# A change to a kernel

A Trainium2 kernel in Tile. Each change is traced through the code before it is run; then its result is given, and at the end why.

## The inputs

From the reference program:

~~~python
D_MODEL = 1024
BATCH = 1
SEQ = 512
DEPTH = 2
GRID_W = 64
CTX_LEN = 256
D_FF = 2816
GLA_HEADS = 4
GLA_DK = 64
GLA_DV = 128
GLA_QK = GLA_HEADS * GLA_DK
GLA_V = GLA_HEADS * GLA_DV
GLA_RANK = 16
GLA_TAU = 16.0
GLA_CHUNK = 64
MLA_HEADS = 4
MLA_D_NOPE = 128
MLA_D_ROPE = 64
MLA_D_V = 128
MLA_D_CQ = 384
MLA_D_CKV = 128
MLA_SCALE = (MLA_D_NOPE + MLA_D_ROPE) ** -0.5
NA_HEADS = 16
NA_HEAD_DIM = 64
NA_KH = 8
NA_KW = 16
ROPE_BASE = 10000.0
Q_BLOCK = 128
EPS = 1e-6
N_EVEN = (DEPTH + 1) // 2
N_ODD = DEPTH // 2
ALPHA = (2 * DEPTH) ** 0.25
BETA = (8 * DEPTH) ** -0.25
EVEN_SIZES = (GLA_QK, GLA_QK, GLA_V, GLA_V, GLA_RANK, GLA_RANK, MLA_D_CQ, MLA_D_CKV, MLA_D_ROPE)
EVEN_OUT_IN = GLA_V + MLA_HEADS * MLA_D_V
NA_WIDTH = NA_HEADS * NA_HEAD_DIM
kernel_name = 'hybrid_gla_mla_natten_macaron_deepnorm'
_drawn_inputs = setup_inputs
def setup_inputs(seed: int = 0) -> dict:
    key = jax.random.key(seed)
    it = iter(list(jax.random.split(key, 32)))
    nrm = lambda shape, scale: jax.random.normal(next(it), shape, jnp.float32) * scale
    D = D_MODEL
    gate_base = jnp.tile(jnp.concatenate([jnp.zeros((2 * D,), jnp.float32), jnp.ones((D,), jnp.float32)]), 3)
    return {
        'x': nrm((BATCH, SEQ, D), 1.0),
        'c': nrm((BATCH, D), 1.0),
        'ctx': nrm((BATCH, CTX_LEN, D), 1.0),
        'c_ctx': nrm((D,), 1.0),
        'ada_w': nrm((DEPTH, D, 9 * D), 0.5 * D ** -0.5),
        'ada_b': gate_base + nrm((DEPTH, 9 * D), 0.02),
        'ffn1_w_in': nrm((DEPTH, D, 2 * D_FF), D ** -0.5),
        'ffn1_w_out': nrm((DEPTH, D_FF, D), BETA * D_FF ** -0.5),
        'ffn2_w_in': nrm((DEPTH, D, 2 * D_FF), D ** -0.5),
        'ffn2_w_out': nrm((DEPTH, D_FF, D), BETA * D_FF ** -0.5),
        'even_w_in': nrm((N_EVEN, D, sum(EVEN_SIZES)), D ** -0.5),
        'gla_wg2_f': nrm((N_EVEN, GLA_RANK, GLA_QK), GLA_RANK ** -0.5),
        'gla_bg_f': nrm((N_EVEN, GLA_QK), 0.5),
        'gla_wg2_b': nrm((N_EVEN, GLA_RANK, GLA_QK), GLA_RANK ** -0.5),
        'gla_bg_b': nrm((N_EVEN, GLA_QK), 0.5),
        'gla_norm_g': 1.0 + nrm((N_EVEN, GLA_DV), 0.02),
        'mla_q_norm_g': 1.0 + nrm((N_EVEN, MLA_D_CQ), 0.02),
        'mla_kv_norm_g': 1.0 + nrm((N_EVEN, MLA_D_CKV), 0.02),
        'mla_w_uq': nrm((N_EVEN, MLA_D_CQ, MLA_HEADS * (MLA_D_NOPE + MLA_D_ROPE)), MLA_D_CQ ** -0.5),
        'mla_w_ukv': nrm((N_EVEN, MLA_D_CKV, MLA_HEADS * (MLA_D_NOPE + MLA_D_V)), MLA_D_CKV ** -0.5),
        'even_w_out': nrm((N_EVEN, EVEN_OUT_IN, D), BETA * EVEN_OUT_IN ** -0.5),
        'na_w_in': nrm((N_ODD, D, 3 * NA_WIDTH), D ** -0.5),
        'na_rpb': nrm((N_ODD, NA_HEADS, 2 * NA_KH - 1, 2 * NA_KW - 1), 0.5),
        'na_w_out': nrm((N_ODD, NA_WIDTH, D), BETA * NA_WIDTH ** -0.5),
    }
def setup_inputs(seed=0):
    import zlib
    import numpy as np
    out = dict(_drawn_inputs(seed))
    spreads = {}
    factors = {'gla_wg2_f': 2.762,
     'gla_wg2_b': 2.682,
     'gla_norm_g': 8.0,
     'mla_q_norm_g': 8.0,
     'mla_kv_norm_g': 8.0,
     'na_rpb': 4.718}
    for name, (base, spread) in spreads.items():
        noise = np.random.default_rng([zlib.crc32(name.encode()), seed]).standard_normal(out[name].shape)
        drawn = base * np.exp(spread * noise) if base else spread * noise
        out[name] = __import__('jax').numpy.asarray(drawn.astype(out[name].dtype))
    for name, factor in factors.items():
        out[name] = (out[name] * factor).astype(out[name].dtype)
    return out
~~~

## The kernel

This version passes the check below.

~~~python
from contextlib import ExitStack
import numpy as np
import concourse.bass as bass
import concourse.tile as tile
from concourse import mybir
from concourse.masks import make_identity
F32 = mybir.dt.float32
F32R = mybir.dt.float32r
BF16 = mybir.dt.bfloat16
U8 = mybir.dt.uint8
AF = mybir.ActivationFunctionType
ALU = mybir.AluOpType
AX = mybir.AxisListType
D = 1024
S = 512
CTX = 256
GRID_W = 64
ROWS = S // GRID_W
DFF = 2816
NF = DFF // 128
KT = D // 128
ALPHA = 4 ** 0.25
EPS = 1e-6
TAU = 16.0
LEVELS = (64, 32, 16, 8, 4, 2, 1)
LAT = (0, 1, 2, 3)
CTXT = (4, 5)
ALLT = (4, 5, 0, 1, 2, 3)
NEG = -1e30
class Net:
    def __init__(self, tc, a, es):
        self.tc, self.nc, self.a = tc, tc.nc, a
        nc = self.nc
        pool = lambda n, bufs=1, space=None: es.enter_context(
            tc.tile_pool(name=n, bufs=bufs, space=space) if space is not None else tc.tile_pool(name=n, bufs=bufs))
        self.const = pool("const")
        self.small = pool("small", 4)
        self.wp = pool("wp", 3)
        self.xp = pool("xp", 1)
        self.ps = pool("ps", 1, bass.MemoryType.PSUM)
        self.dram = pool("dram", 1, bass.MemoryType.DRAM)
        self.n, self.eo = 0, False
        c = self.const
        self.ident = c.tile([128, 128], F32, name="ident")
        make_identity(nc, self.ident)
        self.neghalf = c.tile([128, 8], F32, name="neghalf")
        nc.vector.memset(self.neghalf, -0.5)
        self.mod = [[c.tile([128, 72], F32, name=f"mod{l}{w}") for w in range(2)] for l in range(2)]
        self.adab = c.tile([128, 144], F32, name="adab")
        nc.scalar.dma_start(self.adab, a["ada_b"])
        scales = self.adab.rearrange("p (l g c k) -> p (l g) c k", l=2, g=3, c=3)[:, :, 1]
        nc.vector.tensor_scalar_add(scales, scales, 1.0)
        self.sil = c.tile([128, 2, 1024], F32, name="sil")
        nc.scalar.dma_start(self.sil, a["cvec"])
        nc.scalar.activation(self.sil, self.sil, AF.Silu)
        self.x = {}
        for i in ALLT:
            src = a["x"][i * 128:(i + 1) * 128] if i < 4 else a["ctx"][(i - 4) * 128:(i - 3) * 128]
            self.x[i] = self.X(name="x")
            nc.gpsimd.dma_start(self.x[i], src)
        self.xd = self.dram.tile([6, 128, 1024], F32, name="xd")
    def loadconst(self):
        nc, a, c = self.nc, self.a, self.const
        ld = lambda n, shape, dt=F32: (lambda t: (nc.scalar.dma_start(t, a[n]), t)[1])(c.tile(shape, dt, name=n))
        self.tri = ld("tri", [128, 256])
        self.swp = ld("swp", [128, 384])
        self.wg = ld("wg", [33, 512])
        self.gn = ld("gn", [128, 128])
        self.qkg = ld("qkg", [128, 4])
        self.mask = c.tile([128, 7, 128], U8, name="mask")
        nc.gpsimd.tensor_copy(self.mask, self.raw(a["mask"], 896)[:, :896].rearrange("p (l t) -> p l t", l=7))
    def nm(self, s):
        self.n += 1
        return f"{s}_{self.n}"
    def T(self, pool, tag, bufs, shape, dt=F32, name=None):
        return pool.tile(list(shape), dt, tag=tag, bufs=bufs, name=self.nm(name or tag))
    def X(self, shape=(128, 1024), dt=F32, name="x"):
        return self.T(self.xp, "X", 6, shape, dt, name)
    def XA(self, shape=(128, 2, 512), dt=F32R, name="xa"):
        return self.T(self.xp, "XA", 8, shape, dt, name)
    def XB(self, shape=(128, 2, 256), dt=F32R, name="xb"):
        return self.T(self.xp, "XB", 8, shape, dt, name)
    def t2(self, shape=(128, 512), dt=F32, name="t2"):
        return self.T(self.xp, "t2", 2, shape, dt, name)
    def MM(self):
        return self.T(self.ps, "mm", 2, [128, 1024])
    def OP(self):
        return self.T(self.ps, "op", 2, [128, 512])
    def OQ(self):
        return self.T(self.ps, "oq", 2, [128, 512])
    def EO(self):
        self.eo = not self.eo
        return self.OP() if self.eo else self.OQ()
    def sm(self, w, name="s"):
        return self.small.tile([128, w], F32, tag=f"{name}{w}", name=self.nm(name))
    def raw(self, src, cols=1024):
        t = self.T(self.wp, "raw", 3, [128, 1024])
        self.nc.sync.dma_start(t[:, :cols], src)
        return t
    def weight(self, src, cols=1024, pool=None, tag="wi", bufs=4):
        t = self.raw(src, cols)
        pool = pool or self.wp
        h = self.T(pool, tag + "H", bufs, [128, 1024], F32R)
        l = self.T(pool, tag + "L", bufs, [128, 1024], F32R)
        self.nc.scalar.copy(h[:, :cols], t[:, :cols])
        self.nc.vector.tensor_sub(l[:, :cols], t[:, :cols], h[:, :cols].bitcast(F32))
        return h, l
    def mm3(self, out, w, x, start, stop):
        mm = self.nc.tensor.matmul
        mm(out, lhsT=w[0], rhs=x[0], start=start, stop=False)
        mm(out, lhsT=w[0], rhs=x[1], start=False, stop=False)
        self.last = mm(out, lhsT=w[1], rhs=x[0], start=False, stop=stop).ins
    def hl(self, h, l, src):
        self.nc.scalar.copy(h, src)
        self.nc.vector.tensor_sub(l, src, h.bitcast(F32))
    def ada(self, l, j, who=(0, 1)):
        nc = self.nc
        t = self.raw(self.a["ada_w"][l, j])
        for w in who:
            junk = self.T(self.small, "junk", 1, [128, 1024], BF16)
            m = self.mod[l][w]
            nc.vector.tensor_tensor_reduce(out=junk, in0=t, in1=self.sil[:, w], scale=1.0,
                                           scalar=self.adab[:, l * 72 + j:l * 72 + j + 1],
                                           op0=ALU.mult, op1=ALU.add, accum_out=m[:, j:j + 1])
            if j in (23, 71):
                nc.vector.tensor_scalar_mul(m[:, j - 7:j + 1], m[:, j - 7:j + 1], 0.5)
    def ada_jobs(self, l, lo, hi):
        for j in range(lo, hi):
            yield (l, j, (0,)) if l == 1 and j >= 40 else (l, j, (0, 1))
    def gate_row(self, l, chunk, w, pool):
        nc = self.nc
        g = self.T(pool, "gate", 2, [128, 1024])
        for half in range(2):
            ps = self.EO()
            cb = self.t2(name="gcb")
            for k in range(4):
                col = chunk * 8 + half * 4 + k
                cbk = cb[:, k * 128:(k + 1) * 128]
                nc.vector.tensor_copy(cbk, self.mod[l][w][:, col:col + 1].to_broadcast([128, 128]))
                nc.tensor.matmul(ps[:, k * 128:(k + 1) * 128], lhsT=cbk, rhs=self.ident, start=True, stop=True)
            nc.scalar.copy(g[:, half * 512:(half + 1) * 512], ps)
        return g
    def layer_norm(self, x):
        nc = self.nc
        st = self.sm(12, "bst").rearrange("p (a b) -> p a b", a=2)
        for h in range(2):
            nc.vector.bn_stats(st[:, h], x[:, h * 512:(h + 1) * 512])
        mv = self.sm(2, "mv")
        nc.vector.bn_aggr(mv, st)
        r = self.rsqrt(mv[:, 1:2], 1.0)
        nb = self.sm(1, "nb")
        nc.vector.tensor_scalar(nb, mv[:, 0:1], r, -1.0, op0=ALU.mult, op1=ALU.mult)
        nc.scalar.activation(x, x, AF.Identity, bias=nb, scale=r)
    def rsqrt(self, v, scale):
        nc = self.nc
        w = v.shape[-1]
        e = self.sm(w, "rse")
        nc.gpsimd.tensor_scalar(e, v, scale, EPS, op0=ALU.mult, op1=ALU.add)
        r = self.sm(w, "rsr")
        nc.gpsimd.tensor_tensor(r, e, self.neghalf[:, :w], op=ALU.pow)
        return r
    def feature_tile(self, src, k, lat, mods=None, perm=False, bank=None):
        nc = self.nc
        tiles = LAT if lat else CTXT
        n = 128 * len(tiles)
        ps = (bank or self.EO)()
        for j, i in enumerate(tiles):
            nc.tensor.transpose(ps[:, j * 128:(j + 1) * 128], src(i), self.ident)
        hl = (self.XA if lat else self.XB)(name="xT")
        if mods is None:
            self.hl(hl[:, 0], hl[:, 1], ps[:, :n])
            return hl
        t = self.t2(name="fmt")[:, :n]
        l, w, sh = mods
        m = self.mod[l][w]
        kw = dict(func=AF.Identity, scale=m[:, (sh + 1) * 8 + k:(sh + 1) * 8 + k + 1],
                  bias=m[:, sh * 8 + k:sh * 8 + k + 1])
        if perm:
            v = ps.rearrange("p (r c) -> p r c", r=ROWS)
            nc.scalar.activation(t[:, 64:].rearrange("p (c r) -> p r c", r=ROWS), v[:, :, :56], **kw)
            nc.scalar.activation(t[:, :64].rearrange("p (c r) -> p r c", r=ROWS), v[:, :, 56:], **kw)
        else:
            nc.scalar.activation(t, ps[:, :n], **kw)
        self.hl(hl[:, 0], hl[:, 1], t)
        return hl
    def feature_major(self, lat, mods, perm=False):
        x = self.x
        return [self.feature_tile(lambda i: x[i][:, k * 128:(k + 1) * 128], k, lat, mods, perm) for k in range(KT)]
    def ffn(self, l, which, with_ctx, jobs=(), first=None):
        with self.tc.tile_pool(name=self.nm("ffn"), bufs=1) as fp:
            self.ffn_body(fp, l, which, with_ctx, list(jobs), first)
    def ffn_body(self, fp, l, which, with_ctx, jobs, first):
        nc, a = self.nc, self.a
        sh = 0 if which == 1 else 6
        win, wout = a[f"ffn{which}_w_in"][l], a[f"ffn{which}_w_out"][l]
        xc, xl = [], []
        tiles = ALLT if with_ctx else LAT
        gates = {}
        groups, f = [], 0
        for g in (2, 2, 3, 3, 3, 3, 3, 3):
            groups.append(list(range(f, f + g)))
            f += g
        hT, wo = {}, {}
        x = self.x
        def feature(k, lat):
            (xl if lat else xc).append(self.feature_tile(lambda i: x[i][:, k * 128:(k + 1) * 128], k, lat, (l, 0 if lat else 1, sh),
                                                           bank=self.OP if with_ctx else None))
        def glu(g, u, n):
            sg = self.T(fp, "sg", 2, [128, 512])[:, :n]
            nc.scalar.activation(sg, g, AF.Silu)
            nc.vector.tensor_mul(sg, u, sg)
            hl = self.T(fp, f"hT{n}", 4, [128, 2, n], F32R)
            self.hl(hl[:, 0], hl[:, 1], sg)
            return hl
        def weights(f):
            w = [self.weight(win[f, hk]) for hk in range(2)]
            return lambda k, gu: [p[:, (k % 4) * 256 + gu * 128:(k % 4) * 256 + gu * 128 + 128] for p in w[k // 4]]
        def part(ws, k, gu, ps, lat, mixed=False):
            n = 512 if lat else 256
            t = (xl if lat else xc)[k]
            self.mm3(ps[:, gu * n:(gu + 1) * n], ws(k, gu), (t[:, 0], t[:, 1]),
                     k == 0 and not (mixed and gu), k == KT - 1 and not (mixed and not gu))
        def act(f, pc, pl):
            hT[f] = {}
            if with_ctx:
                hT[f]["c"] = glu(pc[:, :256], pc[:, 256:], 256)
            hT[f]["l"] = glu(pl[:, :512], pl[:, 512:], 512)
            wo[f] = self.weight(wout[f], 1024, fp, "wo", 3)
        def start(fs):
            ws = [weights(f) for f in fs] if not first else None
            pc = [self.OQ() for f in fs] if with_ctx else [None] * len(fs)
            pl = [self.MM() for f in fs]
            for part_lat in ((None,) if first else (False, True)):
                for k in range(KT):
                    if first:
                        first(k)
                    for lat in (False, True):
                        if (part_lat is None or lat == part_lat) and (lat or with_ctx):
                            feature(k, lat)
                    if ws is None:
                        ws = [weights(f) for f in fs]
                    for lat in (False, True):
                        if (part_lat is None or lat == part_lat) and (lat or with_ctx):
                            for n in range(len(fs)):
                                for gu in range(2):
                                    part(ws[n], k, gu, (pl if lat else pc)[n], lat, not lat)
            for n, f in enumerate(fs):
                act(f, pc[n], pl[n])
            for i in tiles:
                nc.gpsimd.tensor_scalar(x[i], x[i], ALPHA, 0.0, op0=ALU.mult, op1=ALU.add)
        def inproj(f):
            ws = weights(f)
            pc = None
            if with_ctx:
                pc = self.OQ()
                for gu in range(2):
                    for k in range(KT):
                        part(ws, k, gu, pc, False)
            pl = self.MM()
            for gu in range(2):
                for k in range(KT):
                    part(ws, k, gu, pl, True)
            act(f, pc, pl)
        def outproj(gi):
            fs = groups[gi]
            if not gates:
                with self.tc.issue_after(self.last):
                    gates["l"] = self.gate_row(l, sh + 2, 0, fp)
                    if with_ctx:
                        gates["c"] = self.gate_row(l, sh + 2, 1, fp)
            for i in tiles:
                for half in range(2):
                    ps = self.EO()
                    for n, f in enumerate(fs):
                        h = hT[f]["l"] if i < 4 else hT[f]["c"]
                        o = (i % 4) * 128
                        hs = [h[:, p, o:o + 128] for p in range(2)]
                        self.mm3(ps, hs, [p[:, half * 512:(half + 1) * 512] for p in wo[f]], n == 0, n == len(fs) - 1)
                    hv = slice(half * 512, (half + 1) * 512)
                    t = self.T(fp, "y", 2, [128, 512])
                    nc.vector.tensor_mul(t, ps, gates["l" if i < 4 else "c"][:, hv])
                    eng = nc.gpsimd if gi < len(groups) - 1 else nc.vector
                    eng.tensor_add(self.x[i][:, hv], self.x[i][:, hv], t)
                if gi == len(groups) - 1:
                    self.layer_norm(self.x[i])
        per = -(-(len(jobs) - 8) // (NF - 2))
        pend = None
        for gi, fs in enumerate(groups):
            if gi == 0:
                start(fs)
            for f in fs:
                if gi:
                    inproj(f)
                for _ in range(8 if f == 0 else 0 if f == 1 else per):
                    if jobs:
                        self.ada(*jobs.pop(0))
                if pend is not None:
                    outproj(pend)
                    pend = None
            pend = gi
        outproj(pend)
    def tokpart(self, tl, tc_, k, i):
        t, o = (tl, i * 128) if i < 4 else (tc_, (i - 4) * 128)
        return [t[k][:, p, o:o + 128] for p in range(2)]
    def feat_product(self, parts, tl, tc_, ks):
        ps = self.MM()
        for lo, n, t in ((0, 512, tl), (512, 256, tc_)):
            for j, k in enumerate(ks):
                self.mm3(ps[:, lo:lo + n], parts[j], (t[k][:, 0], t[k][:, 1]), j == 0, j == len(ks) - 1)
        return ps[:, :768]
    def token_major(self, src, tl, tc_, evac, tiles):
        acc = {}
        big = None
        for n, i in enumerate(tiles):
            if i < 4:
                if i % 2 == 0:
                    big = self.MM()
                acc[i] = big[:, (i % 2) * 512:(i % 2) * 512 + 512]
            else:
                acc[i] = self.OQ()
        for c in range(4):
            w = self.weight(src[c])
            for i in tiles:
                for kk in range(2):
                    k = 2 * c + kk
                    self.mm3(acc[i], self.tokpart(tl, tc_, k, i), [p[:, kk * 512:(kk + 1) * 512] for p in w],
                             k == 0, k == KT - 1)
        for i in tiles:
            evac(i, acc[i])
    def token_major_last(self, src, tl, tc_, evac, tiles):
        w = [self.weight(src[c]) for c in range(4)]
        for i in tiles:
            ps = self.EO()
            for k in range(KT):
                self.mm3(ps, self.tokpart(tl, tc_, k, i), [p[:, (k % 2) * 512:(k % 2) * 512 + 512] for p in w[k // 2]],
                         k == 0, k == KT - 1)
            evac(i, ps)
    def spill(self, tiles):
        for i in tiles:
            self.nc.gpsimd.dma_start(self.xd[i], self.x[i])
        self.x = {}
    def mixer_out(self, src, tl, tc_, l, tiles):
        nc = self.nc
        with self.tc.tile_pool(name=self.nm("mo"), bufs=1) as mp:
            with self.tc.issue_after(self.last):
                gates = {0: self.gate_row(l, 5, 0, mp)}
                if tc_ is not None:
                    gates[1] = self.gate_row(l, 5, 1, mp)
            y = {}
            def evac(half):
                def f(i, ps):
                    if half == 0:
                        y[i] = self.X(name="x")
                    hv = slice(half * 512, (half + 1) * 512)
                    nc.vector.tensor_mul(y[i][:, hv], ps, gates[i // 4][:, hv])
                    if half:
                        xr = self.raw(self.xd[i])
                        nc.vector.scalar_tensor_tensor(y[i], xr, ALPHA, y[i], op0=ALU.mult, op1=ALU.add)
                        self.layer_norm(y[i])
                        self.x[i] = y[i]
                return f
            self.token_major(src[0], tl, tc_, evac(0), tiles)
            self.token_major_last(src[1], tl, tc_, evac(1), tiles)
    def even(self):
        nc, a, tc = self.nc, self.a, self.tc
        xc = self.feature_major(False, (0, 1, 3))
        xl = self.feature_major(True, (0, 0, 3))
        self.spill(ALLT)
        with tc.tile_pool(name="ev", bufs=1) as ep:
            sr = {i: self.T(ep, "sr", 6, [128, 512]) for i in range(6)}
            kr = (self.T(ep, "krl", 1, [128, 2, 512], F32R), self.T(ep, "krc", 1, [128, 2, 256], F32R))
            with tc.tile_pool(name="gla", bufs=1) as gp:
                T3 = lambda name: self.T(gp, "T3", 14, [128, 768], F32, name)
                def fm(m):
                    w = self.weight(a["even_fm"][m])
                    return self.feat_product([[p[:, k * 128:(k + 1) * 128] for p in w] for k in range(KT)], xl, xc, range(KT))
                lr = T3("lrkr")
                nc.scalar.copy(lr, fm(4))
                nc.vector.memset(lr[32:33, :], 1.0)
                bc = self.gla_gates(gp, lr, T3, sr)
                q, k = [], []
                for p in range(2):
                    t = T3("gq")
                    nc.scalar.mul(t, fm(p), 64 ** -0.5)
                    q.append(t)
                    t = T3("gk")
                    nc.scalar.copy(t, fm(2 + p))
                    k.append(t)
                self.rope_key(lr, T3, kr)
                att = [self.gla_levels(T3, q[p], k[p], bc[p]) for p in range(2)]
                cn = [self.X([128, 2, 512], name="cn") for _ in range(3)]
                cn = {i: cn[i // 2][:, i % 2] for i in range(6)}
                def evac_c(i, ps):
                    nc.scalar.copy(cn[i], ps)
                    ss = self.sm(2, "ss")
                    sq = self.t2(name="sq")
                    nc.scalar.activation(sq[:, :384], ps[:, :384], AF.Square, accum_out=ss[:, 0:1])
                    nc.scalar.activation(sq[:, 384:], ps[:, 384:], AF.Square, accum_out=ss[:, 1:2])
                    rq = self.rsqrt(ss[:, 0:1], 1.0 / 384)
                    rk = self.rsqrt(ss[:, 1:2], 1.0 / 128)
                    nc.vector.tensor_scalar_mul(cn[i][:, :384], cn[i][:, :384], rq)
                    nc.vector.tensor_scalar_mul(cn[i][:, 384:], cn[i][:, 384:], rk)
                v = [self.X([128, 2, 512], name="gv") for _ in range(3)]
                v = {i: v[i // 2][:, i % 2] for i in range(6)}
                self.token_major(a["even_tm"][0], xl, xc, lambda i, ps: nc.scalar.copy(v[i], ps), ALLT)
                gnb = self.gn.unsqueeze(1).to_broadcast([128, 4, 128])
                def evac_r(i, ps):
                    nc.scalar.activation(sr[i], ps, AF.Silu)
                    s4 = sr[i].rearrange("p (h d) -> p h d", h=4)
                    nc.gpsimd.tensor_mul(s4, s4, gnb)
                self.token_major(a["even_tm"][1], xl, xc, evac_r, ALLT)
                for p in range(2):
                    self.gla_out(gp, T3, p, q[p], k[p], bc[p], att[p], v, sr)
                self.token_major(a["even_tm"][2], xl, xc, evac_c, ALLT)
            with tc.tile_pool(name="mla", bufs=1) as mp:
                om = self.mla(mp, cn, kr)
                tc_ = [self.feature_tile(lambda i: sr[i][:, kk * 128:(kk + 1) * 128], kk, False) for kk in range(4)]
                tl = [self.feature_tile(lambda i: sr[i][:, kk * 128:(kk + 1) * 128], kk, True) for kk in range(4)]
                for h in range(4):
                    t = self.XB(name="xT")
                    self.hl(t[:, 0], t[:, 1], om[h][:, 512:])
                    tc_.append(t)
                    t = self.XA(name="xT")
                    self.hl(t[:, 0], t[:, 1], om[h][:, :512])
                    tl.append(t)
        self.mixer_out(a["even_out"], tl, tc_, 0, ALLT)
    def rope_key(self, lrkr, T3, kr):
        nc = self.nc
        ps = self.MM()
        for lo, n in ((0, 512), (512, 256)):
            nc.tensor.matmul(ps[:, lo:lo + n], lhsT=self.swp[64:128, 128:256], rhs=lrkr[64:128, lo:lo + n],
                             start=True, stop=True)
        t = T3("krt")
        nc.scalar.copy(t, ps[:, :768])
        self.rope(t, kr)
    def rope(self, t, dst):
        nc = self.nc
        sw = self.OP()
        nc.tensor.matmul(sw, lhsT=self.swp[:, 0:128], rhs=t[:, :512], start=True, stop=True)
        cs = self.raw(self.a["cossin"])
        m = self.t2(name="rp")
        nc.vector.tensor_mul(m, sw, cs[:, 512:])
        nc.vector.tensor_mul(t[:, :512], t[:, :512], cs[:, :512])
        nc.vector.tensor_add(t[:, :512], t[:, :512], m)
        self.hl768(t, dst)
    def hl768(self, t, dst):
        for d, lo, n in ((dst[0], 0, 512), (dst[1], 512, 256)):
            self.hl(d[:, 0], d[:, 1], t[:, lo:lo + n])
        return dst
    def gla_gates(self, gp, lr, T3, tmp):
        nc = self.nc
        bc = [[T3("gb") for d in range(2)] for p in range(2)]
        mn, e = {}, tmp
        for i in range(6):
            ps = self.OP()
            nc.tensor.matmul(ps, lhsT=lr[0:33, i * 128:(i + 1) * 128], rhs=self.wg[0:33, :], start=True, stop=True)
            nc.scalar.activation(e[i], ps, AF.Abs)
            mn[i] = self.X([128, 512], name="gmin")
            nc.vector.tensor_scalar_min(mn[i], ps, 0.0)
            nc.scalar.activation(e[i], e[i], AF.Exp, scale=-1.0)
        for i in range(6):
            nc.scalar.activation(e[i], e[i], AF.Ln, bias=1.0)
            nc.vector.tensor_sub(mn[i], mn[i], e[i])
            cp = self.OP()
            for p in range(2):
                for d in range(2):
                    c = (p * 2 + d) * 128
                    nc.tensor.matmul(cp[:, c:c + 128], lhsT=mn[i][:, d * 256 + p * 128:d * 256 + p * 128 + 128],
                                     rhs=self.tri[:, d * 128:(d + 1) * 128], start=True, stop=True)
            for p in range(2):
                for d in range(2):
                    c = (p * 2 + d) * 128
                    nc.any.tensor_copy(bc[p][d][:, i * 128:(i + 1) * 128], cp[:, c:c + 128])
        return bc
    def gla_levels(self, T3, q, k, bc):
        nc = self.nc
        b, c = bc
        blk = lambda t, w: t.rearrange("p (n t) -> p n t", t=w)
        att = [T3("att").rearrange("p (c t) -> p c t", t=128) for _ in range(2)]
        for lev, h in enumerate((0,) + LEVELS):
            if h == 0:
                se, me = k, q
            else:
                w = 2 * h
                se, me = T3("se"), T3("me")
                nb = 768 // w
                rb = blk(b, w)[:, :, h - 1:h].to_broadcast([128, nb, h])
                rc = blk(c, w)[:, :, h:h + 1].to_broadcast([128, nb, h])
                s_, m_, b_, c_ = blk(se, w), blk(me, w), blk(b, w), blk(c, w)
                nc.vector.tensor_sub(s_[:, :, :h], rb, b_[:, :, :h])
                nc.vector.tensor_sub(s_[:, :, h:], rc, c_[:, :, h:])
                nc.vector.tensor_sub(m_[:, :, :h], c_[:, :, :h], rc)
                nc.vector.tensor_sub(m_[:, :, h:], b_[:, :, h:], rb)
                nc.scalar.activation(se, se, AF.Exp)
                nc.scalar.activation(me, me, AF.Exp)
                nc.gpsimd.tensor_mul(se, se, k)
                nc.gpsimd.tensor_mul(me, me, q)
            for lo, n in ((0, 4), (4, 2)):
                for s in range(2):
                    rows = slice(s * 64, (s + 1) * 64)
                    ps = self.OP()
                    for i in range(lo, lo + n):
                        tok = slice(i * 128, (i + 1) * 128)
                        nc.tensor.matmul(ps[:, (i - lo) * 128:(i - lo + 1) * 128], lhsT=se[rows, tok], rhs=me[rows, tok],
                                         start=True, stop=True)
                    src = ps[:, :n * 128].rearrange("p (c t) -> p c t", t=128)
                    dst = att[s][:, lo:lo + n]
                    if h == 0:
                        nc.scalar.copy(dst, src)
                    else:
                        nc.vector.copy_predicated(dst, self.mask[:, lev - 1].unsqueeze(1).to_broadcast([128, n, 128]), src)
        return att
    def gla_out(self, gp, T3, p, q, k, bc, att, v, sr):
        nc = self.nc
        order = ((4, 5, 0, 1, 2, 3), (5, 4, 3, 2, 1, 0))
        blk = lambda t: t.rearrange("p (n t) -> p n t", t=128)
        qe, st = [], [{}, {}]
        for d in range(2):
            t = bc[d]
            at = 127 if d == 0 else 0
            kd = T3("kd")
            nc.vector.tensor_sub(blk(kd), blk(t)[:, :, at:at + 1].to_broadcast([128, 6, 128]), blk(t))
            nc.scalar.activation(t, t, AF.Exp)
            dec = self.sm(6, "dec")
            nc.vector.tensor_copy(dec, blk(t)[:, :, at])
            nc.gpsimd.tensor_mul(t, t, q)
            qe.append(t)
            nc.scalar.activation(kd, kd, AF.Exp)
            nc.vector.tensor_mul(kd, kd, k)
            prev = None
            for n, i in enumerate(order[d][:5]):
                tp = self.OP()
                nc.tensor.transpose(tp[:, :128], kd[:, i * 128:(i + 1) * 128], self.ident)
                kt = self.T(gp, "kt", 2, [128, 128])
                nc.scalar.copy(kt, tp[:, :128])
                up = self.OP()
                for s in range(2):
                    nc.tensor.matmul(up[s * 64:(s + 1) * 64, :128], lhsT=kt[:, s * 64:(s + 1) * 64],
                                     rhs=v[i][:, (2 * p + s) * 128:(2 * p + s + 1) * 128], start=True, stop=True)
                s_new = self.T(gp, "st", 11, [128, 128])
                if prev is None:
                    nc.vector.tensor_copy(s_new, up[:, :128])
                else:
                    nc.vector.scalar_tensor_tensor(s_new, prev, dec[:, i:i + 1], up[:, :128], op0=ALU.mult, op1=ALU.add)
                prev = s_new
                st[d][order[d][n + 1]] = s_new
        for lo, n in ((0, 4), (4, 2)):
            for s in range(2):
                rows = slice(s * 64, (s + 1) * 64)
                hd = slice((2 * p + s) * 128, (2 * p + s + 1) * 128)
                ps = self.OP()
                for i in range(lo, lo + n):
                    tok = slice(i * 128, (i + 1) * 128)
                    inter = [(d, st[d][i]) for d in range(2) if i in st[d]]
                    out = ps[:, (i - lo) * 128:(i - lo + 1) * 128]
                    nc.tensor.matmul(out, lhsT=att[s][:, i], rhs=v[i][:, hd], start=True, stop=not inter)
                    for m, (d, state) in enumerate(inter):
                        nc.tensor.matmul(out, lhsT=qe[d][rows, tok], rhs=state[rows, :], start=False, stop=m == len(inter) - 1)
                ss = self.sm(n, "gss")
                for i in range(lo, lo + n):
                    junk = self.T(gp, "kt", 2, [128, 128])
                    nc.scalar.activation(junk, ps[:, (i - lo) * 128:(i - lo + 1) * 128], AF.Square,
                                         accum_out=ss[:, i - lo:i - lo + 1])
                r = self.rsqrt(ss, 1.0 / 128)
                for i in range(lo, lo + n):
                    nc.vector.scalar_tensor_tensor(sr[i][:, hd], ps[:, (i - lo) * 128:(i - lo + 1) * 128],
                                                   r[:, i - lo:i - lo + 1], sr[i][:, hd], op0=ALU.mult, op1=ALU.mult)
    def mla(self, mp, cn, kr):
        nc, a = self.nc, self.a
        cl, cc = [], []
        for kk in range(4):
            for lat in (False, True):
                tiles = LAT if lat else CTXT
                n = 128 * len(tiles)
                ps = self.OP()
                for j, i in enumerate(tiles):
                    nc.tensor.transpose(ps[:, j * 128:(j + 1) * 128], cn[i][:, kk * 128:(kk + 1) * 128], self.ident)
                t = self.t2(name="ct")[:, :n]
                nc.scalar.activation(t, ps[:, :n], AF.Copy, scale=self.qkg[:, kk:kk + 1])
                dst = (self.XA if lat else self.XB)(name="cT")
                (cl if lat else cc).append(dst)
                nc.vector.tensor_copy(dst[:, 0], t)
                nc.vector.tensor_sub(dst[:, 1], t, dst[:, 0].bitcast(F32))
        wq = [self.weight(a["uq"][kk], 768, None, "wi") for kk in range(3)]
        wkv = self.weight(a["ukv"])
        qr = []
        for r in range(2):
            ps = self.feat_product([[p[:, 512 + r * 128:512 + (r + 1) * 128] for p in wq[kk]] for kk in range(3)], cl, cc, (0, 1, 2))
            t = self.T(mp, "e", 5, [128, 768])
            nc.scalar.copy(t, ps)
            qr.append((self.XA(), self.XB()))
            self.rope(t, qr[r])
        scale = 192 ** -0.5
        om = []
        def products(h):
            qn, kn = [self.hl768(self.feat_product(pt, cl, cc, ks),
                                 (self.X([128, 2, 512], F32R), self.T(mp, "qkc", 4, [128, 2, 256], F32R)))
                      for pt, ks in (([[p[:, h * 128:(h + 1) * 128] for p in wq[kk]] for kk in range(3)], (0, 1, 2)),
                                     ([[p[:, h * 128:(h + 1) * 128] for p in wkv]], (3,)))]
            vp = self.MM()
            for i in range(6):
                self.mm3(vp[:, i * 128:(i + 1) * 128], self.tokpart(cl, cc, 3, i), [p[:, 512 + h * 128:512 + (h + 1) * 128] for p in wkv],
                         True, True)
            v = [self.T(mp, "v", 4, [128, 768], F32R) for _ in range(2)]
            self.hl(v[0], v[1], vp[:, :768])
            return qn, kn, v
        def scores(h, qn, kn):
            rows = slice((h % 2) * 64, (h % 2) * 64 + 64)
            es = {}
            for i in ALLT:
                lat = i < 4
                nk = 768 if lat else 256
                sp = self.MM()
                spans = ((0, 0, 512), (1, 512, 256)) if lat else ((1, 0, 256),)
                part, off = (0, i * 128) if lat else (1, (i - 4) * 128)
                for pt, lo, n in spans:
                    out = sp[:, lo:lo + n]
                    self.mm3(out, [qn[part][:, x, off:off + 128] for x in range(2)], (kn[pt][:, 0], kn[pt][:, 1]), True, False)
                    self.mm3(out, [qr[h // 2][part][rows, x, off:off + 128] for x in range(2)],
                             (kr[pt][rows, 0], kr[pt][rows, 1]), False, True)
                e = self.T(mp, "e", 5, [128, 768]) if lat else self.T(mp, "ec", 2, [128, 256])
                mx = self.sm(1, "mx")
                nc.vector.reduce_max(out=mx, in_=sp[:, :nk], axis=AX.X)
                nm = self.sm(1, "nm")
                nc.vector.tensor_scalar_mul(nm, mx, -scale)
                sm = self.sm(1, "sum")
                nc.scalar.activation(e, sp[:, :nk], AF.Exp, bias=nm, scale=scale, accum_out=sm)
                ri = self.sm(1, "rinv")
                nc.vector.reciprocal(ri, sm)
                nc.vector.tensor_scalar_mul(e, e, ri)
                es[i] = e
            return es
        def values(h, v, es):
            o = self.T(mp, "om", 4, [128, 768])
            for tiles, ks, lo in ((CTXT, CTXT, 512), (LAT, LAT + CTXT, 0)):
                n = len(tiles) * 128
                op = self.OQ()
                for j, kt in enumerate(ks):
                    tp = self.OP()
                    for m, i in enumerate(tiles):
                        nc.tensor.transpose(tp[:, m * 128:(m + 1) * 128], es[i][:, j * 128:(j + 1) * 128], self.ident)
                    pt = self.XA(name="pT")
                    self.hl(pt[:, 0, :n], pt[:, 1, :n], tp[:, :n])
                    self.mm3(op[:, :n], [t[:, kt * 128:(kt + 1) * 128] for t in v], (pt[:, 0, :n], pt[:, 1, :n]),
                             j == 0, j == len(ks) - 1)
                nc.scalar.copy(o[:, lo:lo + n], op[:, :n])
            om.append(o)
        cur = products(0)
        for h in range(4):
            es = scores(h, cur[0], cur[1])
            nxt = products(h + 1) if h < 3 else None
            values(h, cur[2], es)
            cur = nxt
        return om
    def odd(self):
        nc, a = self.nc, self.a
        xc = self.feature_major(False, (1, 1, 3))
        xl = self.feature_major(True, (1, 0, 3), True)
        self.spill(LAT)
        with self.tc.tile_pool(name="na", bufs=1) as mp:
            o = [self.T(mp, "oT", 8, [128, 512]) for _ in range(8)]
            vq = {}
            def vproj(qd):
                w = [self.weight(a["na_v"][qd, c]) for c in range(2)]
                v = [self.X([128, 2, 2, 256], F32R, name="nv") for _ in range(3)]
                v = {i: v[i // 2][:, i % 2] for i in range(6)}
                for tiles in (CTXT, LAT):
                    ps = self.MM()
                    for n, i in enumerate(tiles):
                        for k in range(KT):
                            self.mm3(ps[:, n * 256:(n + 1) * 256], self.tokpart(xl, xc, k, i),
                                     [p[:, (k % 4) * 256:(k % 4) * 256 + 256] for p in w[k // 4]], k == 0, k == KT - 1)
                        self.hl(v[i][:, 0], v[i][:, 1], ps[:, n * 256:(n + 1) * 256])
                vq[qd] = v
            def qkproj(hp):
                w = self.weight(a["na_fm"][hp])
                ps = self.MM()
                for k in range(KT):
                    self.mm3(ps[:, :512], [p[:, k * 128:(k + 1) * 128] for p in w], (xl[k][:, 0], xl[k][:, 1]), k == 0, k == KT - 1)
                q = self.T(mp, "q", 2, [128, 2, 512], F32R)
                qs = self.t2(name="qs")
                nc.scalar.mul(qs, ps[:, :512], 64 ** -0.5)
                self.hl(q[:, 0], q[:, 1], qs)
                q3 = self.T(mp, "q3", 2, [128, 2, 128], F32R)
                nc.vector.tensor_copy(q3[:, :, :64], q[:, :, 448:].bitcast(F32))
                nc.vector.tensor_copy(q3[:, :, 64:], q[:, :, :64].bitcast(F32))
                w = self.weight(a["na_fm"][8 + hp])
                ps = self.feat_product([[p[:, k * 128:(k + 1) * 128] for p in w] for k in range(KT)], xl, xc, range(KT))
                kk = self.hl768(ps, (self.T(mp, "kl", 2, [128, 2, 512], F32R), self.T(mp, "kc", 2, [128, 2, 256], F32R)))
                return q, q3, kk[0], kk[1]
            cur, bias, pts = {}, {}, {}
            def scores(hp, i, s):
                q, q3, kl, kc = cur[hp]
                rows = slice(s * 64, (s + 1) * 64)
                if i == 0:
                    bias[hp, s] = self.raw(a["na_bias"][hp * 2 + s], 768)
                qh = [q[rows, x, 64 + i * 128:192 + i * 128] for x in range(2)] if i < 3 else [q3[rows, x] for x in range(2)]
                sp = self.OP()
                if i < 3:
                    self.mm3(sp[:, 0:256], qh, [kl[rows, x, i * 128:i * 128 + 256] for x in range(2)], True, True)
                else:
                    self.mm3(sp[:, 0:128], qh, [kl[rows, x, 384:512] for x in range(2)], True, True)
                    self.mm3(sp[:, 128:256], qh, [kl[rows, x, 0:128] for x in range(2)], True, True)
                self.mm3(sp[:, 256:512], qh, [kc[rows, x] for x in range(2)], True, True)
                var = (0, 1, 1, 2)[i]
                e = self.T(mp, "e", 4, [128, 512])
                mx = self.sm(2, "nmx")
                nc.vector.tensor_tensor_reduce(out=e[:, :256], in0=sp[:, :256], in1=bias[hp, s][:, var * 256:(var + 1) * 256],
                                               scale=1.0, scalar=NEG, op0=ALU.add, op1=ALU.max, accum_out=mx[:, 0:1])
                nc.vector.reduce_max(out=mx[:, 1:2], in_=sp[:, 256:], axis=AX.X)
                nm = self.sm(1, "nm")
                nc.vector.tensor_scalar(nm, mx[:, 0:1], mx[:, 1:2], -1.0, op0=ALU.max, op1=ALU.mult)
                su = self.sm(2, "nsu")
                nc.scalar.activation(e[:, :256], e[:, :256], AF.Exp, bias=nm, scale=1.0, accum_out=su[:, 0:1])
                nc.scalar.activation(e[:, 256:], sp[:, 256:], AF.Exp, bias=nm, scale=1.0, accum_out=su[:, 1:2])
                ri = self.sm(1, "nri")
                nc.vector.tensor_add(ri, su[:, 0:1], su[:, 1:2])
                nc.vector.reciprocal(ri, ri)
                nc.vector.tensor_scalar_mul(e, e, ri)
                return e
            def turn(hp, i, s, e):
                if s == 0:
                    pts[hp, i] = self.T(mp, "pt", 2, [128, 2, 4, 2, 128], F32R)
                pt = pts[hp, i]
                tp = self.OQ()
                for j in range(4):
                    nc.tensor.transpose(tp[:, j * 128:(j + 1) * 128], e[:, j * 128:(j + 1) * 128], self.ident)
                self.hl(pt[:, 0, :, s], pt[:, 1, :, s], tp.rearrange("p (j t) -> p j t", j=4))
            def values(hp, i):
                v, pt = vq[hp // 2], pts[hp, i]
                op = self.OQ()
                for j, kt in enumerate((i, (i + 1) % 4, 4, 5)):
                    self.mm3(op[:, :256], [v[kt][:, x, (hp % 2) * 128:(hp % 2) * 128 + 128] for x in range(2)],
                             [pt[:, x, j].rearrange("p s t -> p (s t)") for x in range(2)], j == 0, j == 3)
                for s in range(2):
                    rows = slice(s * 64, (s + 1) * 64)
                    src = op[rows, s * 128:(s + 1) * 128].rearrange("p (c r) -> p c r", r=ROWS)
                    nc.scalar.copy(o[hp][rows].rearrange("p (r c) -> p c r", r=ROWS)[:, i * 16:(i + 1) * 16], src)
            vproj(0)
            cur[0] = qkproj(0)
            units = [(hp, i, s) for hp in range(8) for i in range(4) for s in range(2)]
            es = {}
            for n in range(len(units) + 3):
                if n < len(units):
                    hp, i, s = units[n]
                    es[n] = scores(hp, i, s)
                    if i == 3 and s and hp < 7:
                        if hp % 2:
                            vproj(hp // 2 + 1)
                        cur[hp + 1] = qkproj(hp + 1)
                if 2 <= n < len(units) + 2:
                    turn(*units[n - 2], es.pop(n - 2))
                if n >= 3 and units[n - 3][2]:
                    values(*units[n - 3][:2])
            self.x = {}
            tl = []
            for hp in range(8):
                t = self.XA(name="xT")
                self.hl(t[:, 0], t[:, 1], o[hp])
                tl.append(t)
        self.mixer_out(a["na_out"], tl, None, 1, LAT)
    def run(self, out):
        nc = self.nc
        def first(k):
            self.ada(0, k)
            self.ada(0, 8 + k)
        self.ffn(0, 1, True, self.ada_jobs(0, 16, 72), first)
        self.loadconst()
        self.even()
        self.ffn(0, 2, True, self.ada_jobs(1, 0, 72))
        self.ffn(1, 1, True)
        self.odd()
        self.ffn(1, 2, False)
        for i in LAT:
            nc.sync.dma_start(out[i * 128:(i + 1) * 128], self.x[i])
def build(tc, a, out):
    with ExitStack() as es:
        Net(tc, a, es).run(out)
def layout(inp):
    f = np.float32
    C = np.ascontiguousarray
    d = {}
    d["x"] = C(inp["x"][0])
    d["ctx"] = C(inp["ctx"][0])
    cv = np.stack([np.asarray(inp["c"][0]), np.asarray(inp["c_ctx"])])
    d["cvec"] = C(np.broadcast_to(cv[None], (128, 2, D)))
    d["ada_w"] = C(np.swapaxes(inp["ada_w"], 1, 2).reshape(2, 72, 128, D))
    d["ada_b"] = C(inp["ada_b"].reshape(144, 128).T)
    for n in (1, 2):
        w = inp[f"ffn{n}_w_in"].reshape(2, 2, 4, 128, 2, NF, 128)
        d[f"ffn{n}_w_in"] = C(w.transpose(0, 5, 1, 3, 2, 4, 6).reshape(2, NF, 2, 128, 1024))
        d[f"ffn{n}_w_out"] = C(inp[f"ffn{n}_w_out"].reshape(2, NF, 128, 1024))
    def feat(w):
        return w.reshape(KT, 128, w.shape[1] // 128, 128).transpose(2, 1, 0, 3).reshape(-1, 128, 1024)
    def tok(w):
        return w.reshape(4, 2, 128, w.shape[1] // 512, 512).transpose(3, 0, 2, 1, 4).reshape(-1, 4, 128, 1024)
    dei = np.concatenate([np.arange(0, 64, 2), np.arange(1, 64, 2)])
    w = inp["even_w_in"][0]
    lrkr = np.concatenate([w[:, 1536:1568], np.zeros((D, 32), f), w[:, 2080:2144][:, dei]], 1)
    d["even_fm"] = C(feat(np.concatenate([w[:, :512], lrkr], 1)))
    d["even_tm"] = C(tok(np.concatenate([w[:, 512:1536], w[:, 1568:2080]], 1)))
    d["even_out"] = C(tok(inp["even_w_out"][0]))
    uq = inp["mla_w_uq"][0].reshape(384, 4, 192)
    uq = np.concatenate([uq[:, :, :128].reshape(384, 512), uq[:, :, 128:][:, :, dei].reshape(384, 256)], 1)
    d["uq"] = C(uq.reshape(3, 128, 768))
    ukv = inp["mla_w_ukv"][0].reshape(128, 4, 2, 128)
    d["ukv"] = C(ukv.transpose(0, 2, 1, 3).reshape(128, 1024))
    wg = np.zeros((33, 512), f)
    wg[0:16, :256] = inp["gla_wg2_f"][0]
    wg[16:32, 256:] = inp["gla_wg2_b"][0]
    wg[32, :256] = inp["gla_bg_f"][0]
    wg[32, 256:] = inp["gla_bg_b"][0]
    d["wg"] = wg
    d["gn"] = C(np.broadcast_to(inp["gla_norm_g"][0][None], (128, 128)))
    d["qkg"] = C(np.concatenate([inp["mla_q_norm_g"][0].reshape(3, 128), inp["mla_kv_norm_g"][0].reshape(1, 128)]).T)
    w = inp["na_w_in"][0]
    d["na_fm"] = C(feat(w[:, :2048]))
    d["na_v"] = C(w[:, 2048:].reshape(2, 4, 128, 4, 256).transpose(3, 0, 2, 1, 4).reshape(4, 2, 128, 1024))
    d["na_out"] = C(tok(inp["na_w_out"][0]))
    rpb = inp["na_rpb"][0].reshape(16, -1)
    rpb = np.concatenate([rpb, np.full((16, 1), NEG, f)], 1)
    idx = np.zeros((3, 128, 256), np.int64)
    for vi, (qb, kb) in enumerate((((0, 1), (7, 0, 1, 2)), ((2, 3), (1, 2, 3, 4)), ((6, 7), (5, 6, 7, 0)))):
        place = lambda blocks: [(b * 8 + c, r) for b in blocks for c in range(8) for r in range(8)]
        for qi, (c, r) in enumerate(place(qb)):
            start = min(max(c - 8, 0), GRID_W - 16)
            for ki, (c2, r2) in enumerate(place(kb)):
                ok = start <= c2 < start + 16
                idx[vi, qi, ki] = (r2 - r + 7) * 31 + (c2 - c + 15) if ok else 15 * 31
    d["na_bias"] = C(rpb[:, idx].transpose(0, 2, 1, 3).reshape(16, 128, 768))
    j = np.arange(128)
    d["tri"] = C(np.concatenate([(j[:, None] <= j[None]), (j[:, None] >= j[None])], 1).astype(f) / f(TAU))
    mask = np.stack([(j[:, None] // (2 * h) == j[None] // (2 * h)) & (j[:, None] // h != j[None] // h) for h in LEVELS], 1)
    d["mask"] = C(mask.reshape(128, 896).astype(f))
    r = j % 64
    other = np.where(r < 32, r + 32, r - 32)
    swp = np.zeros((128, 384), f)
    swp[(j // 64) * 64 + other, j] = 1
    swp[64 + r, 128 + j] = 1
    d["swp"] = swp
    t = np.arange(S)
    inv = (f(10000.0) ** (-np.arange(16, dtype=f) / f(16))).astype(f)
    ang = np.concatenate([(t // GRID_W).astype(f)[:, None] * inv, (t % GRID_W).astype(f)[:, None] * inv], 1).T
    cos, sin = np.cos(ang), np.sin(ang)
    d["cossin"] = C(np.concatenate([np.tile(cos, (4, 1)), np.tile(np.concatenate([-sin, sin]), (2, 1))], 1).astype(f))
    return d
def kernel(**inputs):
    import concourse.bacc as bacc
    from concourse.bass_utils import run_bass_kernel_spmd
    arrays = layout({k: np.asarray(v) for k, v in inputs.items()})
    nc = bacc.Bacc("TRN2", target_bir_lowering=False, num_devices=1)
    named = {f"in_{k}_dram": v for k, v in arrays.items()}
    aps = {k: nc.dram_tensor(f"in_{k}_dram", v.shape, mybir.dt.from_np(v.dtype), kind="ExternalInput").ap()
           for k, v in arrays.items()}
    out = nc.dram_tensor("out_0_dram", (S, D), F32, kind="ExternalOutput").ap()
    with tile.TileContext(nc) as tc:
        build(tc, aps, out)
    r = run_bass_kernel_spmd(nc, [named], core_ids=[0])
    return r.results[0]["out_0_dram"].reshape(1, S, D)
~~~

## The check

Each version is built for the chip and then run in the instruction-level simulator with its race detector on. The run must end, and the outputs must be finite and agree with the reference within bounds. A version can fail by a data race, a semaphore race, a deadlock, NaN or inf, wrong values, a read of memory that it has not written, or a refusal by the build. The simulator fills memory that was never written with NaN and refuses most reads of bytes that still belong to an earlier tile. Tile gives a tile its slot at its first write; tiles of one tag take their slots in the order in which the code first writes them, while other ready work may be reordered; a deadlock over slots is found when the kernel is built.

## Change 1, to the kernel above

~~~diff
--- before.py
+++ after.py
@@ -45,7 +45,8 @@
         make_identity(nc, self.ident)
         self.neghalf = c.tile([128, 8], F32, name="neghalf")
         nc.vector.memset(self.neghalf, -0.5)
-        self.mod = [[c.tile([128, 72], F32, name=f"mod{l}{w}") for w in range(2)] for l in range(2)]
+        self.modt = [c.tile([128, 2, 72], F32, name=f"mod{l}") for l in range(2)]
+        self.mod = [[t[:, w] for w in range(2)] for t in self.modt]
         self.adab = c.tile([128, 144], F32, name="adab")
         nc.scalar.dma_start(self.adab, a["ada_b"])
         scales = self.adab.rearrange("p (l g c k) -> p (l g) c k", l=2, g=3, c=3)[:, :, 1]
@@ -53,6 +54,9 @@
         self.sil = c.tile([128, 2, 1024], F32, name="sil")
         nc.scalar.dma_start(self.sil, a["cvec"])
         nc.scalar.activation(self.sil, self.sil, AF.Silu)
+        self.silT = c.tile([128, 8, 2], F32, name="silT")
+        nc.scalar.dma_start(self.silT, a["cvecT"].rearrange("p (k w) -> p k w", w=2))
+        nc.scalar.activation(self.silT, self.silT, AF.Silu)
         self.x = {}
         for i in ALLT:
             src = a["x"][i * 128:(i + 1) * 128] if i < 4 else a["ctx"][(i - 4) * 128:(i - 3) * 128]
@@ -118,15 +122,25 @@
         t = self.raw(self.a["ada_w"][l, j])
         for w in who:
             junk = self.T(self.small, "junk", 1, [128, 1024], BF16)
-            m = self.mod[l][w]
-            nc.vector.tensor_tensor_reduce(out=junk, in0=t, in1=self.sil[:, w], scale=1.0,
-                                           scalar=self.adab[:, l * 72 + j:l * 72 + j + 1],
-                                           op0=ALU.mult, op1=ALU.add, accum_out=m[:, j:j + 1])
-            if j in (23, 71):
-                nc.vector.tensor_scalar_mul(m[:, j - 7:j + 1], m[:, j - 7:j + 1], 0.5)
+            nc.vector.tensor_tensor_reduce(out=junk, in0=t, in1=self.sil[:, w], scale=1.0, scalar=0.0,
+                                           op0=ALU.mult, op1=ALU.add, accum_out=self.mod[l][w][:, j:j + 1])
+    def ada_pe(self, l, j, src):
+        t = self.raw(src)
+        ps = self.OP()
+        for k in range(KT):
+            self.nc.tensor.matmul(ps[:, :2], lhsT=t[:, k * 128:(k + 1) * 128], rhs=self.silT[:, k], start=k == 0, stop=k == KT - 1)
+        self.nc.scalar.copy(self.modt[l][:, :, j], ps[:, :2])
+    def bias(self, l, lo, hi):
+        nc = self.nc
+        m = self.modt[l][:, :, lo:hi]
+        nc.vector.tensor_add(m, m, self.adab[:, l * 72 + lo:l * 72 + hi].unsqueeze(1).to_broadcast([128, 2, hi - lo]))
+        if lo // 8 in (2, 8):
+            nc.vector.tensor_scalar_mul(m, m, 0.5)
     def ada_jobs(self, l, lo, hi):
         for j in range(lo, hi):
-            yield (l, j, (0,)) if l == 1 and j >= 40 else (l, j, (0, 1))
+            yield lambda j=j: self.ada(l, j, (0,) if l == 1 and j >= 48 else (0, 1))
+            if j % 8 == 7:
+                yield lambda j=j: self.bias(l, j - 7, j + 1)
     def gate_row(self, l, chunk, w, pool):
         nc = self.nc
         g = self.T(pool, "gate", 2, [128, 1024])
@@ -293,7 +307,7 @@
                     inproj(f)
                 for _ in range(8 if f == 0 else 0 if f == 1 else per):
                     if jobs:
-                        self.ada(*jobs.pop(0))
+                        jobs.pop(0)()
                 if pend is not None:
                     outproj(pend)
                     pend = None
@@ -762,8 +776,13 @@
     def run(self, out):
         nc = self.nc
         def first(k):
-            self.ada(0, k)
+            if k % 2:
+                self.ada(0, k)
+            else:
+                self.ada_pe(0, k, self.a["ada_n"][k // 2])
             self.ada(0, 8 + k)
+            pair = self.modt[0][:, :, k:k + 9:8]
+            nc.vector.tensor_add(pair, pair, self.adab[:, k:k + 9:8].unsqueeze(1).to_broadcast([128, 2, 2]))
         self.ffn(0, 1, True, self.ada_jobs(0, 16, 72), first)
         self.loadconst()
         self.even()
@@ -785,6 +804,8 @@
     cv = np.stack([np.asarray(inp["c"][0]), np.asarray(inp["c_ctx"])])
     d["cvec"] = C(np.broadcast_to(cv[None], (128, 2, D)))
     d["ada_w"] = C(np.swapaxes(inp["ada_w"], 1, 2).reshape(2, 72, 128, D))
+    d["cvecT"] = C(cv.reshape(2, 8, 128).transpose(2, 1, 0).reshape(128, 16))
+    d["ada_n"] = C(inp["ada_w"][0, :, :1024].reshape(8, 128, 8, 128).transpose(2, 1, 0, 3)[::2].reshape(4, 128, 1024))
     d["ada_b"] = C(inp["ada_b"].reshape(144, 128).T)
     for n in (1, 2):
         w = inp[f"ffn{n}_w_in"].reshape(2, 2, 4, 128, 2, NF, 128)
~~~

### Trace

1. Hunks in order.
   - `modt`: two const tiles [128,2,72]. `self.mod[l][w]` becomes a view `t[:, w]`.
   - `silT`: new const tile [128,8,2], loaded from `a["cvecT"]`, then Silu.
   - `ada`: seed becomes 0.0 and the halving leaves.
   - New `ada_pe`: raw tag, op tag, eight matmuls, ScalarE copy into `modt[l][:, :, j]`.
   - New `bias`: adds `adab` over columns lo..hi for both w, and halves chunks 2 and 8.
   - `ada_jobs`: yields closures, adds a bias job after each eight columns, and moves a threshold from 40 to 48.
   - `ffn_body`: `jobs.pop(0)()`.
   - `first`: even k goes by `ada_pe`, then a paired bias add.
   - `layout`: adds `cvecT` and `ada_n`.

2. Do the new host arrays feed the matmul correctly? `cv` is (2,1024); `reshape(2, 8, 128).transpose(2, 1, 0)` gives [p,k,w], flattened to (128,16). The rearrange `"p (k w) -> p k w"` with w=2 restores it. `ada_n` is `ada_w[0,:,:1024]` as [kd,p,j,c], transposed to [j,p,kd,c]; `[::2]` keeps j=0,2,4,6. So `t[p, k*128+c] = w[k*128+p, j*128+c]`. Call k=0 uses index 0, k=4 index 2, k=6 index 3. The product is out[c,w] = sum over k,p of w[k*128+p, j*128+c] * silu(c_w). That is column j of both rows, so indices and values agree.

3. Is `ada_pe` legal? Both operands are F32 in SBUF, the output is [128,2] in one PSUM bank, `start=k == 0` and `stop=k == KT - 1` bracket one group, and lhsT is 128 by 128. The loop variable `k` inside is local. ScalarE reads PSUM, as the Trainium skill's PSUM page allows, and writes fp32 in SBUF at step 72. The reader and the matmuls share a bank, but Tile orders accesses to one tile. No fault here.

4. Can the extra op tile block the slots? In `start`, with `first` and `with_ctx`, `pc` holds two oq slots and `pl` two mm slots. `feature` takes `bank=self.OP`. In trip k=0, `ada_pe` takes one op slot and its copy frees it; the two features take the next ones and free them through the evacuation. Trip k=1 has no `ada_pe`; trip 6 is as trip 0. No op tile waits for a tile written later. The raw tag has three slots: each ada weight frees after its readers, and `weights` comes after `first(0)`. No cycle.

5. Are columns 0..15 complete before `feature` reads them? Trip k=0: `ada_pe` writes column 0 for both w, `self.ada(0, 8 + k)` writes column 8 for both w, and `pair = self.modt[0][:, :, k:k+9:8]` names columns 0 and 8. Trip 7: slice 7:16:8 is 7 and 15, and odd k writes column 7 by `ada`. Each pair gets `adab` once, with the +1 on columns 8..15 already in `scales`. The add runs before `feature(k, lat)`, which uses exactly columns k and 8+k for sh=0. Closed by `first(k)` standing ahead of the features.

6. Does the bias for the gate chunk arrive before `gate_row`? Jobs of the first ffn: 56 columns plus 7 biases = 63. `per = -(-(63 - 8) // 20)` = 3. At f=0, eight jobs take columns 16..23. At f=1 none. At f=2, which is group 1, three jobs run: bias(0,16,24), columns 24 and 25. Only after them comes `outproj(pend)` with pend=0, which builds the gates from chunk 2. Capacity is 8+60=68 ≥ 63, so all are drained. `lo // 8 in (2, 8)` halves columns 16..23 and 64..71, the same ones as `j in (23, 71)` did. Closed.

7. Do layer 0 biases read written bytes? `ada_jobs(0, 16, 72)` always takes `(0, 1)`, because the condition needs l == 1. So both w of columns 16..71 are written before each bias. The late-bound name is handled by `j=j`; l is fixed in the generator call.

8. Same question for layer 1, `ada_jobs(1, 0, 72)`. The jobs number 72+9=81, `per` = ceil(73/20)=4, capacity 88, so every job executes. First trip: columns 0..7 with `(0, 1)`, then bias(1,0,8), both halves written. Middle trip, j=40..47: condition `j >= 48` is false, so w=0 and w=1 are written, and bias(1,40,48) is fine. Trip j=48..55: `self.ada(l, j, (0,) if l == 1 and j >= 48 else (0, 1))` yields `(0,)`, so only `mod[1][0]`, that is `modt[1][:, 0, 48:56]`, is written.

9. What does the following bias(1,48,56) read? `m = self.modt[l][:, :, lo:hi]` is [128,2,8]: both w rows. `nc.vector.tensor_add(m, m, ...)` therefore reads `modt[1][:, 1, 48:56]`. Who writes those bytes earlier? Possible writers of `modt[1]` are `ada` and `bias`, since `ada_pe` and `pair` touch only layer 0. No memset exists for `modt`, and const is a pool held for the whole kernel with `mod1` under its own name. The first access to these bytes is this read, so they still hold the simulator's fill of NaN. The same happens in bias(1,56,64) and bias(1,64,72), the last with a multiply too.

10. Could the old code have had the same read? No: its seed came as the scalar of each reduction, and its halving worked on `self.mod[l][w]` only for w in `who`. Unwritten w=1 columns were never touched.

11. Does the bad data reach an output? Layer 1, w=1, columns 48..71 would be used by the second ffn of layer 1 with context, but `self.ffn(1, 2, False)` uses only LAT, w=0. `odd` uses chunks 3 and 4 for w=1, and `mixer_out(..., None, 1, LAT)` skips the context gate. So the NaN stays in dead columns; the fault is the read itself, and a NaN result on the way.

12. Remaining places. `accum_out=self.mod[l][w][:, j:j + 1]` and the `gate_row` column views select [128,1] as before. The broadcasts of `adab` have matching shapes [128,2,8] and [128,2,2], all fp32 in SBUF from partition 0, so the VectorE quadrant warning is not met. `silT` adds 64 bytes per partition, small.

13. Weighing: arithmetic, order, slots and layout all hold for the columns used. One fault is certain on every schedule: bias(1,48,56) during the second ffn of layer 0 adds onto `modt[1][:, 1, 48:56]`, which nothing has written. The forecast is a refusal for a read of never-written memory, with NaN on the way as the other name. A pass is left only if the check ignores dead columns.

Verdict before the run: it reads memory that it has not written, or goes out of bounds (chance of passing: 8 in 100).

### Result

The version read memory that it had not written, or went out of bounds.

~~~text
RuntimeError: Attempt to read data for sbuf tensor mod1_80 (id: 9) accessed memory that's partially uninitialized
~~~

## Trying a fix

Step 9 found this fault. The message's partially uninitialized sbuf tensor `mod1_80` is layer 1's `modt` tile: `bias` reads both rows where `ada` wrote only w=0, from column 48 on. The repair limits those bias jobs to the written row, matching the `who` choice.

~~~diff
--- before.py
+++ after.py
@@ -133,6 +133,7 @@
     def bias(self, l, lo, hi):
         nc = self.nc
-        m = self.modt[l][:, :, lo:hi]
-        nc.vector.tensor_add(m, m, self.adab[:, l * 72 + lo:l * 72 + hi].unsqueeze(1).to_broadcast([128, 2, hi - lo]))
+        n = 1 if l == 1 and lo >= 48 else 2
+        m = self.modt[l][:, :n, lo:hi]
+        nc.vector.tensor_add(m, m, self.adab[:, l * 72 + lo:l * 72 + hi].unsqueeze(1).to_broadcast([128, n, hi - lo]))
         if lo // 8 in (2, 8):
             nc.vector.tensor_scalar_mul(m, m, 0.5)
~~~

For layer 1 and columns 48 to 71, `n` is 1, so both the add and the halving touch only w=0, which `ada` has written. Every other bias job keeps both rows, both written. No tile, job count or slot changes. The remaining risk is a later fault in layer 1 that the stop hid, but its later readers use w=1 only in columns 0 to 39, so a pass is expected. Chance of passing: 93 in 100.

The patched version passed the check.

The run confirms that confining `bias` to the written row clears the refusal and that nothing behind it fails the check; the patched version was not run on a chip. The patch cures the fault: the unwritten row is no longer read, and no order is added. It gives up only results that nothing uses. The `ada_pe` path and the paired add passed together with it, not each alone. The code shows no other place to mend.

## Why change 1 failed

The deciding rule, refusal of a read of never-written memory, comes from the check. In the passing kernel the bias was the reduction's `scalar`, and the halving stayed within `for w in who`, so unwritten columns were never touched.

By the code only the checker objects: what the two-row view computed for w=1 in columns 48 to 71 of layer 1 reaches no output, because those columns serve only `ffn(1, 2, False)`, which uses w=0 alone. On a chip: not run.

The trace in hindsight. Steps 8 and 9 decided it and hold: step 8 supplied the threshold and step 9 listed every writer of the tile. Step 8 recounts correctly: 81 jobs, `per` 4, capacity 88. Step 6 recounts too: 63 jobs, `per` 3, capacity 68, and the bias of columns 16..23 precedes the first `outproj`. Step 11 rightly keeps the bad values in dead columns.

The result settles the doubt left in step 13: the check does not overlook dead columns. The patched version keeps the `ada_pe` path, the paired add, the layout arrays and the job list unchanged, so the conclusions of steps 2 to 6 stand in the simulator. No step rested on left-out lines.

To carry over. When a per-row operation is merged into one over a combined tile, check that every row of the new view was written for every range, above all where the producer skips rows that nobody uses.
